# A change to a kernel

A Trainium2 kernel in Tile for eight cores. Each change is traced through the code before it is run; then its result is given, and at the end why.

## The inputs

From the reference program:

~~~python
D_MODEL = 1024
BATCH = 1
SEQ = 1024
DEPTH = 1
GRID_W = 64
Q_BLOCK = 128
ROPE_THETA = 10000.0
EPS = 1e-6
MLA_HEADS = 8
MLA_NOPE_DIM = 64
MLA_ROPE_DIM = 32
MLA_V_DIM = 64
Q_LORA_RANK = 256
KV_LORA_RANK = 128
GQA_HEADS = 8
GQA_KV_HEADS = 2
GQA_HEAD_DIM = 64
IN_COLS = (Q_LORA_RANK, KV_LORA_RANK, MLA_ROPE_DIM,
           GQA_HEADS * GQA_HEAD_DIM, GQA_KV_HEADS * GQA_HEAD_DIM, GQA_KV_HEADS * GQA_HEAD_DIM)
D_IN = sum(IN_COLS)
MLA_OUT = MLA_HEADS * MLA_V_DIM
GQA_OUT = GQA_HEADS * GQA_HEAD_DIM
D_MIX = MLA_OUT + GQA_OUT
D_FF = 2816
N_MOD = 9
kernel_name = "hybrid_mla_gqa_macaron_adaln_encoder"
_drawn_inputs = setup_float32
def setup_float32(seed: int = 0) -> dict:
    key = jax.random.key(0)
    ks = jax.random.split(key, 24)
    D, L = D_MODEL, DEPTH
    def w(k, shape, fan_in, mult=1.0):
        return jax.random.normal(k, shape, jnp.float32) * (fan_in ** -0.5) * mult
    def gain(k, shape):
        return 1.0 + 0.02 * jax.random.normal(k, shape, jnp.float32)
    return {
        "x": jax.random.normal(ks[0], (BATCH, SEQ, D), jnp.float32),
        "c": jax.random.normal(ks[1], (BATCH, D), jnp.float32),
        "w_ada": w(ks[2], (L, D, N_MOD * D), D, 0.5),
        "b_ada": 0.02 * jax.random.normal(ks[3], (L, N_MOD * D), jnp.float32),
        "g_ffn1": gain(ks[4], (L, D)),
        "w1_gu": w(ks[5], (L, D, 2 * D_FF), D),
        "w1_down": w(ks[6], (L, D_FF, D), D_FF),
        "g_mix": gain(ks[7], (L, D)),
        "w_in": w(ks[8], (L, D, D_IN), D),
        "g_q_lat": gain(ks[9], (L, Q_LORA_RANK)),
        "w_uq": w(ks[10], (L, Q_LORA_RANK, MLA_HEADS * (MLA_NOPE_DIM + MLA_ROPE_DIM)), Q_LORA_RANK),
        "g_kv_lat": gain(ks[11], (L, KV_LORA_RANK)),
        "w_ukv": w(ks[12], (L, KV_LORA_RANK, MLA_HEADS * (MLA_NOPE_DIM + MLA_V_DIM)), KV_LORA_RANK),
        "g_qhead": gain(ks[13], (L, GQA_HEAD_DIM)),
        "g_khead": gain(ks[14], (L, GQA_HEAD_DIM)),
        "g_out_mla": gain(ks[15], (L, MLA_OUT)),
        "g_out_gqa": gain(ks[16], (L, GQA_OUT)),
        "w_out": w(ks[17], (L, D_MIX, D), D_MIX),
        "g_ffn2": gain(ks[18], (L, D)),
        "w2_gu": w(ks[19], (L, D, 2 * D_FF), D),
        "w2_down": w(ks[20], (L, D_FF, D), D_FF),
        "g_final": gain(ks[21], (D,)),
    }
def setup_float32(seed=0):
    import zlib
    import numpy as np
    out = dict(_drawn_inputs(seed))
    spreads = {}
    factors = {'g_ffn1': 8.0,
     'g_mix': 8.0,
     'g_q_lat': 8.0,
     'g_kv_lat': 8.0,
     'g_qhead': 8.0,
     'g_khead': 8.0,
     'g_out_mla': 64.0,
     'g_out_gqa': 64.0,
     'g_ffn2': 22.379,
     'g_final': 7.561}
    for name, (base, spread) in spreads.items():
        noise = np.random.default_rng([zlib.crc32(name.encode()), seed]).standard_normal(out[name].shape)
        drawn = base * np.exp(spread * noise) if base else spread * noise
        out[name] = __import__('jax').numpy.asarray(drawn.astype(out[name].dtype))
    for name, factor in factors.items():
        out[name] = (out[name] * factor).astype(out[name].dtype)
    return out
def setup_inputs():
    return {k: jnp.asarray(v).astype(jnp.bfloat16) for k, v in setup_float32(0).items()}
~~~

## The kernel

This version passes the check below.

~~~python
import numpy as np
import ml_dtypes
import concourse.bass as bass
import concourse.tile as tile
from concourse import mybir
from concourse.libnrt import PhysicalAddress, logical_to_physical_core_id, get_dma_mask_from_physical
BF = mybir.dt.bfloat16
F32 = mybir.dt.float32
HF = mybir.dt.float16
I32 = mybir.dt.int32
AF = mybir.ActivationFunctionType
ALU = mybir.AluOpType
AX = mybir.AxisListType
POOL = mybir.EngineType.Pool
GROUPS = [list(range(8))]
EPS = 1e-6
CORES = ("core_a", "core_b", "hbm")
HALF = 1408
def input_shard_spec():
    return {
        "x": (None, ("core_a", "core_b"), None),
        "c": (None, CORES),
        "w_ada": (None, CORES, None),
        "w1_down": (None, "hbm", None),
    }
def _peer(arm, r):
    phys = logical_to_physical_core_id(arm.logical - arm.logical % 8 + r, arm.node_id_4)
    pa = PhysicalAddress.from_phys(phys, arm.node_id_4)
    return dict(pid=pa.pnc, routing_id=pa.rid, dma_engine_mask=get_dma_mask_from_physical(arm.pa.phys, phys))
def _rope_table():
    pos = np.arange(1024)
    row, col = (pos // 64).astype(np.float32), (pos % 64).astype(np.float32)
    def angles(dim):
        ad = dim // 2
        inv = 10000.0 ** (-(np.arange(ad // 2, dtype=np.float32) * 2.0 / ad))
        return row[:, None] * inv[None], col[:, None] * inv[None]
    parts = []
    for dim in (64, 32):
        ar, ac = angles(dim)
        parts.append(np.concatenate([np.cos(ar), np.cos(ar), np.cos(ac), np.cos(ac)], 1))
        parts.append(np.concatenate([-np.sin(ar), np.sin(ar), -np.sin(ac), np.sin(ac)], 1))
    return np.concatenate(parts, 1).astype(np.float32)
def kernel(tc, ins, outs):
    nc = tc.nc
    V, S, G, PE = nc.vector, nc.scalar, nc.gpsimd, nc.tensor
    ident_d = nc.inline_tensor(np.eye(128).astype(ml_dtypes.bfloat16), name="ident_const")
    rope_d = nc.inline_tensor(_rope_table(), name="rope_const")
    from contextlib import ExitStack
    root = ExitStack()
    with root:
        def pool(name, bufs=1, **kw):
            return root.enter_context(tc.sbuf_pool(name=name, bufs=bufs, **kw))
        per = pool("per")
        ring = pool("ring", bufs=11)
        def wtile(name):
            return ring.tile([128, 4096], BF, name=name, tag="w")
        ident = per.tile([128, 128], BF, name="ident")
        identh = per.tile([128, 128], HF, name="identh")
        identf = per.tile([128, 128], F32, name="identf")
        onesf = per.tile([128, 128], F32, name="onesf")
        onesb = per.tile([128, 1], BF, name="onesb")
        rows2 = per.tile([32, 128], BF, name="rows2")
        rows = per.tile([128, 128], BF, name="rows")
        vecT = per.tile([128, 107], F32, name="vecT")
        modT = per.tile([128, 72], F32, name="modT")
        gt1 = per.tile([128, 8], F32, name="gt1")
        gt2 = per.tile([128, 8], F32, name="gt2")
        Am = per.tile([128, 8], F32, name="Am")
        A2 = per.tile([128, 8], F32, name="A2")
        A1 = per.tile([128, 8], F32, name="A1")
        rope = per.tile([128, 192], F32, name="rope")
        gq = per.tile([128, 64], BF, name="gq")
        gk = per.tile([128, 64], BF, name="gk")
        gfin = per.tile([128, 1024], BF, name="gfin")
        x1T = per.tile([128, 8, 128], F32, name="x1T")
        hT = per.tile([128, 8, 128], HF, name="hT")
        oT = per.tile([128, 8, 128], HF, name="oT")
        x2T = per.tile([128, 8, 128], F32, name="x2T")
        w_reg = per.tile([128, 9216], BF, name="w_reg")
        wada = w_reg[:, :9216]
        w_out = w_reg[:, :8192].rearrange("p (k f) -> p k f", k=8)
        wsrc = per.tile([128, 512], BF, name="wsrc")
        w_uq = per.tile([128, 2, 768], BF, name="w_uq")
        w_ukv = per.tile([128, 8, 2, 64], BF, name="w_ukv")
        kT_m = per.tile([128, 8, 8, 128], HF, name="kT_m")
        v_m = per.tile([128, 8, 8, 65], BF, name="v_m")
        kT_g = per.tile([128, 8, 2, 128], HF, name="kT_g")
        v_g = per.tile([128, 8, 2, 65], BF, name="v_g")
        mg1 = per.tile([128, 8, 16], F32, name="mg1")
        mg2 = per.tile([128, 8, 56], F32, name="mg2")
        small = pool("small", bufs=2)
        tmp = pool("tmp", bufs=3)
        sq = pool("sq", bufs=3)
        tags = [0]
        def newton(out, ss, n, mean_scale):
            tags[0] += 1
            v = small.tile([128, 16], F32, name="nt_v", tag="nt_v")[:, :n]
            xh = small.tile([128, 16], F32, name="nt_h", tag="nt_h")[:, :n]
            t = small.tile([128, 16], F32, name="nt_t", tag="nt_t")[:, :n]
            V.tensor_scalar(v, ss, mean_scale, EPS, op0=ALU.mult, op1=ALU.add)
            V.tensor_scalar(out.bitcast(I32), v.bitcast(I32), -0.5, float(0x5F3759DF), op0=ALU.mult, op1=ALU.add)
            V.tensor_scalar(xh, v, -0.5, None, op0=ALU.mult)
            for _ in range(2):
                if n == 1:
                    V.scalar_tensor_tensor(t, out, out, xh, op0=ALU.mult, op1=ALU.mult)
                else:
                    V.tensor_tensor(t, out, out, op=ALU.mult)
                    V.tensor_tensor(t, t, xh, op=ALU.mult)
                V.scalar_tensor_tensor(out, t, 1.5, out, op0=ALU.add, op1=ALU.mult)
        def allgather(dst, src, stream):
            with tc.collective(replica_groups=GROUPS, shared_outs=[dst], sems=1, stream=stream) as cc:
                (s,) = cc.sems
                pat = "R p f -> S p R f" if len(src.shape) == 2 else "R p a f -> S p R a f"
                inc = cc.remote_dma_broadcast_einops(dst, src, remote_sem=s, repeat=pat)
                cc.wait_inc(s, inc, acquire=[dst])
        early_cm = tc.sbuf_pool(name="early", bufs=1)
        early = early_cm.__enter__()
        cT = early.tile([128, 1], BF, name="cT")
        xT = early.tile([128, 8, 128], BF, name="xT")
        yrecv = early.tile([128, 8, 128], HF, name="yrecv")
        xp = early.tile([128, 1024], BF, name="xp")
        xo = early.tile([128, 1024], BF, name="xo")
        V.memset(wsrc[:], 0.0)
        nc.sync.dma_start(out=cT[:], in_=ins["c"][0, :].unsqueeze(1))
        nc.sync.dma_start(out=wada[:, 0:2048], in_=ins["w_ada"][0, :, 0:2048])
        pid = nc.sync.partition_id()
        par = pid % 2
        nc.sync.dma_start(out=xo[:], in_=ins["x"][0, bass.ds(par * 128, 128), :])
        nc.sync.dma_start(out=xp[:], in_=ins["x"][0, bass.ds((1 - par) * 128, 128), :])
        def load_rows(eng, t, lo, n, ap):
            eng.dma_start(out=t[lo:lo + n, :], in_=ap.rearrange("(r p) -> r p", p=128))
        S.dma_start(out=ident[:], in_=ident_d[:, :])
        load_rows(S, rows, 0, 72, ins["b_ada"][0, :])
        load_rows(S, rows, 72, 8, ins["g_ffn1"][0, :])
        g1w = (256, 384, 384, 384)
        g1o = (0, 256, 640, 1024)
        wa1, wb1 = [], []
        def load_w1(lst, nm, base, i, gate=None):
            t = wtile(f"w1{nm}{i}")[:].rearrange("p (k f) -> p k f", k=8)[:, :, :g1w[i]]
            if gate is not None:
                V.tensor_copy(t[0:1, 0, 0:1], gate)
            nc.sync.dma_start(out=t, in_=ins["w1_gu"][0, :, bass.ds(par * HALF + (base + g1o[i]), g1w[i])].rearrange("(k p) f -> p k f", p=128))
            lst.append(t)
        load_w1(wa1, "a", 0, 0)
        def loads_2():
            load_w1(wb1, "b", 2816, 0, mg1[0:1, 0, 0:1])
            for i in range(1, 4):
                load_w1(wa1, "a", 0, i)
                load_w1(wb1, "b", 2816, i)
            load_rows(nc.sync, rows2, 0, 8, ins["g_mix"][0, :])
            load_rows(nc.sync, rows2, 8, 8, ins["g_ffn2"][0, :])
            load_rows(nc.sync, rows2, 16, 4, ins["g_out_mla"][0, :])
            load_rows(nc.sync, rows2, 20, 4, ins["g_out_gqa"][0, :])
            load_rows(nc.sync, rows2, 24, 2, ins["g_q_lat"][0, :])
            load_rows(nc.sync, rows2, 26, 1, ins["g_kv_lat"][0, :])
            for i in range(3):
                n = min(4, 11 - 4 * i)
                t = wtile(f"w1d{i}")[:].rearrange("p (k f) -> p k f", k=4)[:, :n, :]
                nc.sync.dma_start(out=t, in_=ins["w1_down"][0, i * 512:i * 512 + n * 128, :].rearrange("(k p) f -> p k f", p=128))
                wd1.append(t)
                if i == 0:
                    nc.sync.dma_start(out=wada[:, 2048:9216], in_=ins["w_ada"][0, :, 2048:9216])
            for i in range(3):
                n = min(3, 8 - 3 * i)
                t = wtile(f"win{i}")[:, :n * 1184].rearrange("p (k f) -> p k f", k=n)
                nc.sync.dma_start(out=t, in_=ins["w_in"][0, i * 384:i * 384 + n * 128, :].rearrange("(k p) f -> p k f", p=128))
                w_in.extend(t[:, k, :] for k in range(n))
            nc.sync.dma_start(out=rope[:], in_=rope_d[bass.ds(pid * 128, 128), :])
            nc.sync.dma_start(out=gq[:], in_=ins["g_qhead"][0:1, :].to_broadcast([128, 64]))
            nc.sync.dma_start(out=gk[:], in_=ins["g_khead"][0:1, :].to_broadcast([128, 64]))
            nc.sync.dma_start(out=w_ukv[:], in_=ins["w_ukv"][0].rearrange("p (h a f) -> p h a f", h=8, a=2))
            nc.sync.dma_start(out=w_uq[:], in_=ins["w_uq"][0].rearrange("(k p) f -> p k f", p=128))
        wd1, w_in = [], []
        V.memset(onesf[:], 1.0)
        V.memset(onesb[:], 1.0)
        G.memset(kT_g[64:128], 0.0)
        G.memset(kT_g[64:65], -1.0)
        G.memset(kT_m[96:128], 0.0)
        G.memset(kT_m[96:97], -1.0)
        ps1_cm = tc.psum_pool(name="ps1", bufs=8)
        ps1 = ps1_cm.__enter__()
        def bank(p, dt=F32, name="bk"):
            return p.tile([128, 512] if dt == F32 else [128, 1024], dt, name=name, tag="bk")
        cth = small.tile([128, 1], F32, name="cth")
        cact = small.tile([128, 1], F32, name="cact")
        chl = small.tile([128, 2], BF, name="chl")
        chalf = small.tile([128, 1], F32, name="chalf")
        S.activation(cth[:], cT[:], AF.Tanh, scale=0.5)
        V.tensor_scalar(chalf[:], cT[:], 0.5, None, op0=ALU.mult)
        V.scalar_tensor_tensor(cact[:], cth[:], 1.0, chalf[:], op0=ALU.add, op1=ALU.mult)
        V.tensor_copy(chl[:, 0:1], cact[:])
        V.tensor_tensor(chl[:, 1:2], cact[:], chl[:, 0:1], op=ALU.subtract)
        def ada(lo, n, gath, stream):
            ps = bank(ps1)
            for m in range(n):
                PE.matmul(ps[:, 2 * m:2 * m + 2], lhsT=wada[:, (lo + m) * 128:(lo + m + 1) * 128], rhs=chl[:], start=True, stop=True)
            mp = small.tile([128, 56], F32, name="mp", tag="mp")
            V.tensor_reduce(mp[:, :n], ps[:, :2 * n].rearrange("p (m s) -> p m s", s=2), axis=AX.X, op=ALU.add)
            allgather(gath[:], mp[:, :n], stream)
        def warm(n):
            ps = bank(ps1)
            for _ in range(n):
                PE.matmul(ps[:], lhsT=wsrc[:, 0:128], rhs=wsrc[:], start=True, stop=True)
        warm(9)
        ada(0, 16, mg1, "mod1")
        loads_2()
        ssx = small.tile([128, 2], F32, name="ssx")
        rsx = small.tile([128, 2], F32, name="rsx")
        junk = early.tile([128, 1024], F32, name="junk")
        S.activation(junk[:], xo[:], AF.Square, accum_out=ssx[:, 1:2])
        S.activation(junk[:], xp[:], AF.Square, accum_out=ssx[:, 0:1])
        newton(rsx[:], ssx[:], 2, 1.0 / 1024)
        xnp = early.tile([128, 1024], HF, name="xnp")
        xno = early.tile([128, 1024], HF, name="xno")
        V.tensor_scalar(xno[:], xo[:], rsx[:, 1:2], None, op0=ALU.mult)
        V.tensor_scalar(xnp[:], xp[:], rsx[:, 0:1], None, op0=ALU.mult)
        V.tensor_copy(identh[:], ident[:])
        V.tensor_copy(identf[:], ident[:])
        psv = bank(ps1, BF)
        PE.transpose(psv[:, :80], rows[:80, :], ident[:80, :80])
        V.tensor_copy(vecT[:, :80], psv[:, :80])
        for q in range(2):
            psx = bank(ps1, BF)
            for j in range(4):
                PE.transpose(psx[:, j * 128:(j + 1) * 128], xo[:, (q * 4 + j) * 128:(q * 4 + j + 1) * 128], ident[:])
            S.copy(xT[:, q * 4:q * 4 + 4, :], psx[:, :512].rearrange("p (j t) -> p j t", j=4))
        warm(8)
        V.tensor_reduce(modT[:, 0:16], mg1[:].rearrange("p r m -> p m r"), axis=AX.X, op=ALU.add)
        V.tensor_tensor(modT[:, 0:16], modT[:, 0:16], vecT[:, 0:16], op=ALU.add)
        V.scalar_tensor_tensor(A1[:], modT[:, 8:16], 1.0, vecT[:, 72:80], op0=ALU.add, op1=ALU.mult)
        h1T = early.tile([128, 8, 256], HF, name="h1T")
        for j in range(8):
            psx = bank(ps1, HF)
            PE.transpose(psx[:, 0:128], xnp[:, j * 128:(j + 1) * 128], identh[:])
            PE.transpose(psx[:, 128:256], xno[:, j * 128:(j + 1) * 128], identh[:])
            if j % 2 == 0:
                V.tensor_scalar(h1T[:, j, :], psx[:, :256], A1[:, j:j + 1], modT[:, j:j + 1], op0=ALU.mult, op1=ALU.add)
            else:
                S.activation(h1T[:, j, :], psx[:, :256], AF.Identity, scale=A1[:, j:j + 1], bias=modT[:, j:j + 1])
        act1 = early.tile([128, 11, 256], HF, name="act1")
        def glu(ps, dst):
            th = tmp.tile([128, 256], F32, name="th", tag="th")
            u = tmp.tile([128, 256], F32, name="u", tag="u")
            S.activation(th[:], ps[:, 0:256], AF.Tanh, scale=0.5)
            V.scalar_tensor_tensor(u[:], th[:], 1.0, ps[:, 0:256], op0=ALU.add, op1=ALU.mult)
            V.scalar_tensor_tensor(dst, u[:], 1.0 / 32, ps[:, 256:512], op0=ALU.mult, op1=ALU.mult)
        def up1(ps, wt, o, cc_):
            for k in range(8):
                PE.matmul(ps[:, o:o + 256], lhsT=wt[:, k, cc_ * 128:(cc_ + 1) * 128], rhs=h1T[:, k, :], start=(k == 0), stop=(k == 7))
        ch = 0
        for i in range(4):
            if i == 0:
                p2 = [bank(ps1), bank(ps1)]
                for wt, o in ((wa1[0], 0), (wb1[0], 256)):
                    for cc_ in range(2):
                        up1(p2[cc_], wt, o, cc_)
                for cc_ in range(2):
                    glu(p2[cc_], act1[:, cc_, :])
                ch = 2
                continue
            for cc_ in range(3):
                ps = bank(ps1)
                up1(ps, wa1[i], 0, cc_)
                up1(ps, wb1[i], 256, cc_)
                glu(ps, act1[:, ch, :])
                ch += 1
        ada(16, 56, mg2, "mod2")
        psv = bank(ps1, BF)
        PE.transpose(psv[:, :27], rows2[:27, :], ident[:27, :27])
        V.tensor_copy(vecT[:, 80:107], psv[:, :27])
        V.tensor_reduce(modT[:, 16:72], mg2[:].rearrange("p r m -> p m r"), axis=AX.X, op=ALU.add)
        V.tensor_tensor(modT[:, 16:72], modT[:, 16:72], vecT[:, 16:72], op=ALU.add)
        V.tensor_scalar(gt1[:], modT[:, 16:24], 8.0, None, op0=ALU.mult)
        V.tensor_scalar(gt2[:], modT[:, 64:72], 8.0, None, op0=ALU.mult)
        V.scalar_tensor_tensor(Am[:], modT[:, 32:40], 1.0, vecT[:, 80:88], op0=ALU.add, op1=ALU.mult)
        V.scalar_tensor_tensor(A2[:], modT[:, 56:64], 1.0, vecT[:, 88:96], op0=ALU.add, op1=ALU.mult)
        shm, gtm, sh2 = modT[:, 24:32], modT[:, 40:48], modT[:, 48:56]
        ysend = early.tile([128, 8, 128], HF, name="ysend")
        def down1(q, lo):
            ps = bank(ps1)
            for e in range(2):
                j = q * 2 + e
                for k in range(11):
                    PE.matmul(ps[:, e * 128:e * 128 + 128], lhsT=wd1[k // 4][:, k % 4, j * 128:(j + 1) * 128], rhs=act1[:, k, lo:lo + 128], start=(k == 0), stop=(k == 10))
            return ps
        for q in range(4):
            ps = down1(q, 0)
            (V.tensor_copy if q % 2 else S.copy)(ysend[:, 2 * q:2 * q + 2, :], ps[:, :256].rearrange("p (e t) -> p e t", e=2))
        with tc.collective(replica_groups=GROUPS, shared_outs=[yrecv[:]], sems=1, stream="y1") as cc:
            (s,) = cc.sems
            for arm in tc.SwitchCoreId([POOL], n=128):
                cc.remote_dma(yrecv[:], ysend[:], remote_sem=s, **_peer(arm, (arm.logical % 8) ^ 1))
            cc.wait_inc(s, 16, acquire=[yrecv[:]])
        def norm_T(psum, xs, A, sh, dst):
            ss = bank(psum, name="bk")
            sqs = []
            for j in range(8):
                t = sq.tile([128, 128], BF, name="sqt", tag="sqt")
                S.activation(t[:], xs[:, j, :], AF.Square)
                PE.matmul(ss[:, 0:1], lhsT=t[:], rhs=onesb[:], start=(j == 0), stop=(j == 7))
            rs = small.tile([128, 1], F32, name="rs", tag="rs")
            newton(rs[:], ss[:, 0:1], 1, 1.0 / 1024)
            dg = sq.tile([128, 128], F32, name="dg", tag="dg")
            V.tensor_scalar(dg[:], identf[:], rs[:], None, op0=ALU.mult)
            R = bank(psum, name="bk")
            PE.matmul(R[:, :128], lhsT=onesf[:], rhs=dg[:], start=True, stop=True)
            for j in range(8):
                t = sq.tile([128, 128], F32, name="hv", tag="hv")
                V.scalar_tensor_tensor(t[:], xs[:, j, :], A[:, j:j + 1], R[:, :128], op0=ALU.mult, op1=ALU.mult)
                S.activation(dst[:, j, :], t[:], AF.Identity, bias=sh[:, j:j + 1])
        xrt = junk[:].rearrange("p (j t) -> p j t", j=8)
        for q in range(4):
            ps = down1(q, 128)
            for e in range(2):
                j = 2 * q + e
                V.scalar_tensor_tensor(xrt[:, j, :], yrecv[:, j, :], gt1[:, j:j + 1], xT[:, j, :], op0=ALU.mult, op1=ALU.add)
                V.scalar_tensor_tensor(x1T[:, j, :], ps[:, e * 128:e * 128 + 128], gt1[:, j:j + 1], xrt[:, j, :], op0=ALU.mult, op1=ALU.add)
        norm_T(ps1, x1T, Am, shm, hT)
        warm(6)
        early_cm.__exit__(None, None, None)
        wa2, wb2, wd2 = [], [], []
        def load_w2(i, gate=None):
            n = min(512, 2816 - 512 * i)
            for lst, base, nm in ((wa2, 0, "a"), (wb2, 2816, "b")):
                t = wtile(f"w2{nm}{i}")[:].rearrange("p (k f) -> p k f", k=8)[:, :, :n]
                if gate is not None:
                    G.tensor_copy(t[0:1, 0, 0:1], gate)
                    gate = None
                nc.sync.dma_start(out=t, in_=ins["w2_gu"][0, :, base + i * 512:base + i * 512 + n].rearrange("(k p) f -> p k f", p=128))
                lst.append(t)
        def loads_3():
            load_w2(2, kT_m[0:1, 7, 7, 127:128])
            nc.sync.dma_start(out=w_out, in_=ins["w_out"][0].rearrange("(k p) f -> p k f", p=128))
            nc.sync.dma_start(out=gfin[:], in_=ins["g_final"][:].unsqueeze(0).to_broadcast([128, 1024]))
            for i in range(3, 6):
                load_w2(i)
            for i in range(6):
                n = min(4, 22 - 4 * i)
                t = wtile(f"w2d{i}")[:].rearrange("p (k f) -> p k f", k=4)[:, :n, :]
                nc.sync.dma_start(out=t, in_=ins["w2_down"][0, i * 512:i * 512 + n * 128, :].rearrange("(k p) f -> p k f", p=128))
                wd2.append(t)
        load_w2(0)
        load_w2(1)
        mid_cm = tc.sbuf_pool(name="mid", bufs=1, reuse_waits="tile")
        mid = mid_cm.__enter__()
        GCq = mid.tile([128, 64], F32, name="GCq")
        GSq = mid.tile([128, 64], F32, name="GSq")
        GCk = mid.tile([128, 64], F32, name="GCk")
        GSk = mid.tile([128, 64], F32, name="GSk")
        def halves(ap, w):
            return ap.rearrange("p (b s w) -> p b s w", b=2, s=2)
        V.tensor_scalar(gq[:], gq[:], 0.125, None, op0=ALU.mult)
        for gc, gs, g in ((GCk, GSk, gk), (GCq, GSq, gq)):
            V.tensor_tensor(gc[:], rope[:, 0:64], g[:], op=ALU.mult)
            for s_ in range(2):
                V.tensor_tensor(halves(gs[:], 16)[:, :, s_, :], halves(rope[:, 64:128], 16)[:, :, s_, :], halves(g[:], 16)[:, :, 1 - s_, :], op=ALU.mult)
        pzk, pzl, pzq, pzu = bank(ps1), bank(ps1), bank(ps1), bank(ps1)
        for k in range(8):
            for ps, lo, n in ((pzk, 928, 256), (pzl, 256, 160), (pzq, 416, 512), (pzu, 0, 256)):
                PE.matmul(ps[:, :n], lhsT=hT[:, k, :], rhs=w_in[k][:, lo:lo + n], start=(k == 0), stop=(k == 7))
        def rope_apply(dst, src, H, D, C, Sn, rs, nm):
            w = D // 4
            sz = 512 if H == 8 else 128
            t1 = mid.tile([128, sz], F32, name=f"r1{nm}", tag=f"r1_{sz}")[:, :H * D].rearrange("p (h d) -> p h d", h=H)
            t2 = mid.tile([128, sz], F32, name=f"r2{nm}", tag=f"r2_{sz}")[:, :H * D].rearrange("p (h d) -> p h d", h=H)
            V.tensor_tensor(t1, src, C.unsqueeze(1).to_broadcast([128, H, D]), op=ALU.mult)
            for b in range(2):
                for s_ in range(2):
                    o = b * 2 * w + s_ * w
                    i = b * 2 * w + (1 - s_) * w
                    V.tensor_tensor(t2[:, :, o:o + w], src[:, :, i:i + w], Sn[:, o:o + w].unsqueeze(1).to_broadcast([128, H, w]), op=ALU.mult)
            if rs is None:
                V.tensor_tensor(dst, t1, t2, op=ALU.add)
            else:
                V.tensor_tensor(t1, t1, t2, op=ALU.add)
                V.tensor_tensor(dst, t1, rs.unsqueeze(2).to_broadcast([128, H, D]), op=ALU.mult)
        def head_rstd(src, H, nm):
            t = mid.tile([128, H * 64], F32, name=f"hs{nm}")
            ss = mid.tile([128, H], F32, name=f"ss{nm}")
            rs = mid.tile([128, H], F32, name=f"rs{nm}")
            S.activation(t[:], src, AF.Square)
            V.tensor_reduce(ss[:], t[:].rearrange("p (h d) -> p h d", h=H), axis=AX.X, op=ALU.add)
            newton(rs[:], ss[:], H, 1.0 / 64)
            return rs
        vsg = mid.tile([128, 2, 65], BF, name="vsg")
        ksg = mid.tile([64, 2, 128], HF, name="ksg")
        V.memset(vsg[:, :, 64:65], 1.0)
        S.copy(vsg[:, :, 0:64], pzk[:, 128:256].rearrange("p (h d) -> p h d", h=2))
        allgather(v_g[:], vsg[:], "vg")
        rk = head_rstd(pzk[:, 0:128], 2, "k")
        kn = mid.tile([128, 2, 64], HF, name="kn")
        rope_apply(kn[:], pzk[:, 0:128].rearrange("p (h d) -> p h d", h=2), 2, 64, GCk[:], GSk[:], rk[:], "k")
        pst = bank(ps1, HF)
        PE.transpose(pst[:, :128], kn[:].rearrange("p h d -> p (h d)"), identh[:])
        S.copy(ksg[:, 0, :], pst[0:64, :128])
        V.tensor_copy(ksg[:, 1, :], pst[64:128, :128])
        allgather(kT_g[0:64], ksg[:], "kg")
        vsm = mid.tile([128, 8, 65], BF, name="vsm")
        ksm = mid.tile([96, 8, 128], HF, name="ksm")
        V.memset(vsm[:, :, 64:65], 1.0)
        junk2 = mid.tile([128, 256], F32, name="junk2")
        ssl = mid.tile([128, 2], F32, name="ssl")
        rsl = mid.tile([128, 2], F32, name="rsl")
        S.activation(junk2[:, :128], pzl[:, 0:128], AF.Square, accum_out=ssl[:, 0:1])
        newton(rsl[:, 0:1], ssl[:, 0:1], 1, 1.0 / 128)
        kvn = mid.tile([128, 128], HF, name="kvn")
        V.tensor_scalar(kvn[:], pzl[:, 0:128], rsl[:, 0:1], None, op0=ALU.mult)
        kpe = mid.tile([128, 128], HF, name="kpe")
        V.memset(kpe[:], 0.0)
        rope_apply(kpe[:, 64:96].unsqueeze(1), pzl[:, 128:160].unsqueeze(1), 1, 32, rope[:, 128:160], rope[:, 160:192], None, "kp")
        pst = bank(ps1, HF)
        PE.transpose(pst[:, 0:128], kvn[:], identh[:])
        PE.transpose(pst[:, 128:256], kpe[:], identh[:])
        kvT = mid.tile([128, 128], HF, name="kvT")
        V.tensor_scalar(kvT[:], pst[:, 0:128], vecT[:, 106:107], None, op0=ALU.mult)
        S.copy(ksm[64:96], pst[64:96, 128:256].unsqueeze(1).to_broadcast([32, 8, 128]))
        psV = bank(ps1)
        PE.matmul(psV[:, :512], lhsT=kvT[:], rhs=w_ukv[:, :, 1, :], start=True, stop=True)
        S.copy(vsm[:, :, 0:64], psV[:].rearrange("p (h d) -> p h d", h=8))
        allgather(v_m[:], vsm[:], "vm")
        for q in range(2):
            psK = bank(ps1)
            for h in range(4):
                PE.matmul(psK[:, h * 128:(h + 1) * 128], lhsT=w_ukv[:, q * 4 + h, :, :].rearrange("p a f -> p (a f)"), rhs=kvT[:], start=True, stop=True)
            (V.tensor_copy if q else S.copy)(ksm[0:64, q * 4:q * 4 + 4, :], psK[0:64, :].rearrange("p (h t) -> p h t", h=4))
        allgather(kT_m[0:96], ksm[:], "km")
        loads_3()
        qgT = mid.tile([128, 8, 128], HF, name="qgT")
        qmT = mid.tile([128, 8, 128], HF, name="qmT")
        G.memset(qgT[64:128], 0.0)
        G.memset(qmT[96:128], 0.0)
        mBg = mid.tile([128, 136], HF, name="mBg")
        mBm = mid.tile([128, 136], HF, name="mBm")
        V.memset(mBg[:], 0.0)
        V.memset(mBm[:], 0.0)
        qgn = mid.tile([128, 9, 64], HF, name="qgn")
        V.memset(qgn[:, 8, :], 0.0)
        rq = head_rstd(pzq[:, :512], 8, "q")
        rope_apply(qgn[:, 0:8, :], pzq[:].rearrange("p (h d) -> p h d", h=8), 8, 64, GCq[:], GSq[:], rq[:], "q")
        qflat = qgn[:].rearrange("p h d -> p (h d)")
        pst = bank(ps1, HF)
        for h in range(8):
            PE.transpose(pst[:, h * 128:(h + 1) * 128], qflat[:, h * 64:h * 64 + 128], identh[:])
        S.copy(qgT[0:64, 0:4, :], pst[0:64, 0:512].rearrange("p (h t) -> p h t", h=4))
        V.tensor_copy(qgT[0:64, 4:8, :], pst[0:64, 512:1024].rearrange("p (h t) -> p h t", h=4))
        S.activation(junk2[:], pzu[:, :256], AF.Square, accum_out=ssl[:, 1:2])
        newton(rsl[:, 1:2], ssl[:, 1:2], 1, 1.0 / 256)
        qln = mid.tile([128, 256], HF, name="qln")
        V.tensor_scalar(qln[:], pzu[:, :256], rsl[:, 1:2], None, op0=ALU.mult)
        pst = bank(ps1, HF)
        qlT = mid.tile([128, 2, 128], HF, name="qlT")
        for k in range(2):
            PE.transpose(pst[:, k * 128:(k + 1) * 128], qln[:, k * 128:(k + 1) * 128], identh[:])
            V.tensor_scalar(qlT[:, k, :], pst[:, k * 128:(k + 1) * 128], vecT[:, 104 + k:105 + k], 96 ** -0.5, op0=ALU.mult, op1=ALU.mult)
        qmn = mid.tile([128, 800], HF, name="qmn")
        V.memset(qmn[:, 768:800], 0.0)
        qmv = qmn[:, :768].rearrange("p (h d) -> p h d", h=8)
        for q in range(2):
            psq = bank(ps1)
            for k in range(2):
                PE.matmul(psq[:, :384], lhsT=qlT[:, k, :], rhs=w_uq[:, k, q * 384:(q + 1) * 384], start=(k == 0), stop=(k == 1))
            src = psq[:, :384].rearrange("p (h d) -> p h d", h=4)
            S.copy(qmv[:, q * 4:q * 4 + 4, 0:64], src[:, :, 0:64])
            rope_apply(qmv[:, q * 4:q * 4 + 4, 64:96], src[:, :, 64:96], 4, 32, rope[:, 128:160], rope[:, 160:192], None, f"m{q}")
        pst = bank(ps1, HF)
        for h in range(8):
            PE.transpose(pst[:, h * 128:(h + 1) * 128], qmn[:, h * 96:h * 96 + 128], identh[:])
        S.copy(qmT[0:96, 0:4, :], pst[0:96, 0:512].rearrange("p (h t) -> p h t", h=4))
        V.tensor_copy(qmT[0:96, 4:8, :], pst[0:96, 512:1024].rearrange("p (h t) -> p h t", h=4))
        ps1_cm.__exit__(None, None, None)
        osb = mid.tile([128, 512], F32, name="osb", tag="r1_512")
        on = mid.tile([128, 512], HF, name="on")
        with tc.sbuf_pool(name="ptp", bufs=3) as ptp, tc.psum_pool(name="pS", bufs=2, reuse_waits="tile") as pS, tc.psum_pool(name="pT", bufs=2, reuse_waits="tile") as pT, \
                tc.psum_pool(name="pO", bufs=1, reuse_waits="tile") as pO:
            def heads():
                for h in range(8):
                    kv = h // 4
                    yield dict(h=h, K=128, row=64, qT=qgT, mB=mBg, kT=lambda lo, n, kv=kv: kT_g[:, lo:lo + n, kv, :],
                               v=lambda kt, kv=kv: v_g[:, kt, kv, :], scale=1.0, oc=4, gcol=100)
                for h in range(8):
                    yield dict(h=h, K=128, row=96, qT=qmT, mB=mBm, kT=lambda lo, n, h=h: kT_m[:, lo:lo + n, h, :],
                               v=lambda kt, h=h: v_m[:, kt, h, :], scale=1.0, oc=0, gcol=96)
            def scores(d):
                h, K = d["h"], d["K"]
                ps = pS.tile([128, 1024], F32, name="s", tag="s")
                for q in range(2):
                    PE.matmul(ps[:, q * 512:(q + 1) * 512], lhsT=d["qT"][0:K, h, :], rhs=d["kT"](q * 4, 4), start=True, stop=True)
                V.tensor_reduce(d["mB"][:, d["row"] + h:d["row"] + h + 1], ps[:], axis=AX.X, op=ALU.max)
            def probs(d):
                h, K, row = d["h"], d["K"], d["row"]
                pm = pO.tile([128, 128], F32, name="pm", tag="pm")
                PE.matmul(pm[:], lhsT=d["mB"][:, h:h + 128], rhs=identh[:], start=True, stop=True)
                S.copy(d["qT"][row:row + 1, h, :], pm[row:row + 1, :])
                pt = ptp.tile([128, 8, 128], BF, name="pt", tag="pt")
                for q in range(2):
                    st = pT.tile([128, 4, 128], F32, name="st", tag="st")
                    for i in range(4):
                        PE.matmul(st[:, i, :], lhsT=d["kT"](q * 4 + i, 1).rearrange("p o t -> p (o t)"), rhs=d["qT"][0:K, h, :], start=True, stop=True)
                    S.activation(pt[:, q * 4:q * 4 + 4, :], st[:], AF.Exp, scale=d["scale"])
                d["pt"] = pt
            state = {}
            def values(d):
                h = d["h"]
                if h % 4 == 0:
                    state["o"] = pO.tile([128, 4, 65], F32, name="o", tag="o")
                o = state["o"]
                for kt in range(8):
                    PE.matmul(o[:, h % 4, :], lhsT=d["pt"][:, kt, :], rhs=d["v"](kt), start=(kt == 0), stop=(kt == 7))
                if h % 4 == 3:
                    rc = small.tile([128, 4], F32, name="rc", tag="rc")
                    V.reciprocal(rc[:], o[:, :, 64])
                    lo = (h // 4) * 256
                    V.tensor_tensor(osb[:, lo:lo + 256].rearrange("p (h d) -> p h d", h=4), o[:, :, 0:64], rc[:].unsqueeze(2).to_broadcast([128, 4, 64]), op=ALU.mult)
                if h == 7:
                    sso = small.tile([128, 1], F32, name="sso", tag="sso")
                    rso = small.tile([128, 1], F32, name="rso", tag="rso")
                    S.activation(on[:], osb[:], AF.Square, accum_out=sso[:])
                    newton(rso[:], sso[:], 1, 1.0 / 512)
                    V.tensor_scalar(on[:], osb[:], rso[:], None, op0=ALU.mult)
                    pt_ = pO.tile([128, 512], HF, name="ot", tag="pm")
                    for c_ in range(4):
                        PE.transpose(pt_[:, c_ * 128:(c_ + 1) * 128], on[:, c_ * 128:(c_ + 1) * 128], identh[:])
                    for c_ in range(4):
                        V.tensor_scalar(oT[:, d["oc"] + c_, :], pt_[:, c_ * 128:(c_ + 1) * 128], vecT[:, d["gcol"] + c_:d["gcol"] + c_ + 1], None, op0=ALU.mult)
            hs = list(heads())
            n = len(hs)
            for i in range(n + 2):
                if i < n:
                    scores(hs[i])
                if 0 <= i - 1 < n:
                    probs(hs[i - 1])
                if 0 <= i - 2 < n:
                    values(hs[i - 2])
        ps2 = root.enter_context(tc.psum_pool(name="ps2", bufs=8, reuse_waits="tile"))
        for j in range(8):
            ps = bank(ps2)
            for n_, k in enumerate((4, 5, 6, 7, 0, 1, 2, 3)):
                PE.matmul(ps[:, :128], lhsT=w_out[:, k, j * 128:(j + 1) * 128], rhs=oT[:, k, :], start=(n_ == 0), stop=(n_ == 7))
            V.scalar_tensor_tensor(x2T[:, j, :], ps[:, :128], gtm[:, j:j + 1], x1T[:, j, :], op0=ALU.mult, op1=ALU.add)
        norm_T(ps2, x2T, A2, sh2, hT)
        mid_cm.__exit__(None, None, None)
        late = root.enter_context(tc.sbuf_pool(name="late", bufs=1, reuse_waits="tile"))
        act2 = late.tile([128, 22, 128], HF, name="act2")
        for c2 in range(11):
            ps = bank(ps2)
            for wl, o in ((wa2, 0), (wb2, 256)):
                for e in range(2):
                    c_ = c2 * 2 + e
                    wt = wl[c_ // 4]
                    for k in range(8):
                        PE.matmul(ps[:, o + e * 128:o + e * 128 + 128], lhsT=wt[:, k, (c_ % 4) * 128:(c_ % 4 + 1) * 128], rhs=hT[:, k, :], start=(k == 0), stop=(k == 7))
            glu(ps, act2[:, 2 * c2:2 * c2 + 2, :].rearrange("p a t -> p (a t)"))
        x3T = late.tile([128, 8, 128], F32, name="x3T")
        ssf = small.tile([128, 4], F32, name="ssf")
        ofin = late.tile([128, 1024], BF, name="ofin")
        rall = late.tile([128, 8], F32, name="rall")
        V.memset(rall[:], 1.0)
        for q in range(4):
            px = bank(ps2)
            for e in range(2):
                j = q * 2 + e
                ps = bank(ps2)
                for k in range(22):
                    PE.matmul(ps[:, :128], lhsT=wd2[k // 4][:, k % 4, j * 128:(j + 1) * 128], rhs=act2[:, k, :], start=(k == 0), stop=(k == 21))
                V.scalar_tensor_tensor(x3T[:, j, :], ps[:, :128], gt2[:, j:j + 1], x2T[:, j, :], op0=ALU.mult, op1=ALU.add)
                PE.transpose(px[:, e * 128:(e + 1) * 128], x3T[:, j, :], identf[:])
            jk = late.tile([128, 256], F32, name=f"jk{q}")
            S.activation(jk[:], px[:, :256], AF.Square, accum_out=ssf[:, q:q + 1])
            V.tensor_tensor(ofin[:, q * 256:(q + 1) * 256], px[:, :256], gfin[:, q * 256:(q + 1) * 256], op=ALU.mult)
        sst = small.tile([128, 1], F32, name="sst")
        rsf = small.tile([128, 1], F32, name="rsf")
        V.tensor_reduce(sst[:], ssf[:], axis=AX.X, op=ALU.add)
        newton(rsf[:], sst[:], 1, 1.0 / 1024)
        gat = kT_m[:].bitcast(BF).rearrange("p r h t -> p r (h t)")
        with tc.collective(replica_groups=GROUPS, shared_outs=[kT_m[:], rall[:]], sems=5, stream="out") as cc:
            for arm in tc.SwitchCoreId([POOL], n=128):
                r = arm.logical % 8
                for q in range(4):
                    cc.remote_dma(gat[:, r, q * 256:(q + 1) * 256], ofin[:, q * 256:(q + 1) * 256], remote_sem=cc.sems[q], **_peer(arm, 0))
                cc.remote_dma(rall[:, r:r + 1], rsf[:], remote_sem=cc.sems[4], **_peer(arm, 0))
                if r == 0:
                    tot = 0
                    for p in range(8):
                        qp = logical_to_physical_core_id(arm.logical + p, arm.node_id_4)
                        tot += get_dma_mask_from_physical(qp, arm.pa.phys).bit_count()
                    for q in range(4):
                        cc.wait_inc(cc.sems[q], tot, acquire=[gat[:, :, q * 256:(q + 1) * 256]])
                    cc.wait_inc(cc.sems[4], tot, acquire=[rall[:]])
        ob = late.tile([128, 8, 1024], BF, name="ob")
        ov = outs[0][0, :, :].rearrange("(r p) f -> p r f", r=8)
        for r in range(8):
            if r in (2, 5):
                S.activation(ob[:, r, :], gat[:, r, :], AF.Copy, scale=rall[:, r:r + 1])
            else:
                V.tensor_scalar(ob[:, r, :], gat[:, r, :], rall[:, r:r + 1], None, op0=ALU.mult)
            if r % 2:
                nc.sync.dma_start(out=ov[:, r - 1:r + 1, :], in_=ob[:, r - 1:r + 1, :])
~~~

## The check

Each version is built for the chip and then run in the instruction-level simulator with its race detector on. The run must end, and the outputs must be finite and agree with the reference within bounds. A version can fail by a data race, a semaphore race, a deadlock, NaN or inf, wrong values, a read of memory that it has not written, or a refusal by the build. The simulator fills memory that was never written with NaN and refuses most reads of bytes that still belong to an earlier tile. Tile gives a tile its slot at its first write; tiles of one tag take their slots in the order in which the code first writes them, while other ready work may be reordered; a deadlock over slots is found when the kernel is built. The race detector takes semaphore waits and drains, with what follows from them, as order. Queue order serves between TensorE's matmuls and transposes, except in the row-tile case below; on another engine it does not order a compute instruction's write after an earlier compute instruction's read, whatever the distance. It also counts as data races, when nothing orders them, two engines on one PSUM bank and 32-partition quadrant, reads included; two matmuls from different row tiles of one tiling mode into one bank and quadrant; and two Pool instructions in which different Q7 cores both read or both write the same 16 partitions, the cores being counted from each operand's start partition. A wait on an engine's compute instruction covers its earlier compute instructions. Most reads of SBUF or PSUM bytes last written under another tensor's name are refused, padding included.

## Change 1, to the kernel above

~~~diff
--- before.py
+++ after.py
@@ -48,6 +48,7 @@
     from contextlib import ExitStack
     root = ExitStack()
     with root:
+        root.enter_context(tc.manual_schedule(engines={POOL, mybir.EngineType.SP}))
         def pool(name, bufs=1, **kw):
             return root.enter_context(tc.sbuf_pool(name=name, bufs=bufs, **kw))
         per = pool("per")
@@ -68,6 +69,8 @@
         Am = per.tile([128, 8], F32, name="Am")
         A2 = per.tile([128, 8], F32, name="A2")
         A1 = per.tile([128, 8], F32, name="A1")
+        qgT = per.tile([128, 8, 128], HF, name="qgT")
+        qmT = per.tile([128, 8, 128], HF, name="qmT")
         rope = per.tile([128, 192], F32, name="rope")
         gq = per.tile([128, 64], BF, name="gq")
         gk = per.tile([128, 64], BF, name="gk")
@@ -173,10 +176,6 @@
         wd1, w_in = [], []
         V.memset(onesf[:], 1.0)
         V.memset(onesb[:], 1.0)
-        G.memset(kT_g[64:128], 0.0)
-        G.memset(kT_g[64:65], -1.0)
-        G.memset(kT_m[96:128], 0.0)
-        G.memset(kT_m[96:97], -1.0)
         ps1_cm = tc.psum_pool(name="ps1", bufs=8)
         ps1 = ps1_cm.__enter__()
         def bank(p, dt=F32, name="bk"):
@@ -204,6 +203,12 @@
         warm(9)
         ada(0, 16, mg1, "mod1")
         loads_2()
+        G.memset(kT_g[64:128].bitcast(F32), 0.0)
+        G.memset(kT_m[96:128].bitcast(F32), 0.0)
+        G.memset(kT_g[64:65], -1.0)
+        G.memset(kT_m[96:97], -1.0)
+        G.memset(qgT[64:128].bitcast(F32), 0.0)
+        G.memset(qmT[96:128].bitcast(F32), 0.0)
         ssx = small.tile([128, 2], F32, name="ssx")
         rsx = small.tile([128, 2], F32, name="rsx")
         junk = early.tile([128, 1024], F32, name="junk")
@@ -425,10 +430,6 @@
             (V.tensor_copy if q else S.copy)(ksm[0:64, q * 4:q * 4 + 4, :], psK[0:64, :].rearrange("p (h t) -> p h t", h=4))
         allgather(kT_m[0:96], ksm[:], "km")
         loads_3()
-        qgT = mid.tile([128, 8, 128], HF, name="qgT")
-        qmT = mid.tile([128, 8, 128], HF, name="qmT")
-        G.memset(qgT[64:128], 0.0)
-        G.memset(qmT[96:128], 0.0)
         mBg = mid.tile([128, 136], HF, name="mBg")
         mBm = mid.tile([128, 136], HF, name="mBm")
         V.memset(mBg[:], 0.0)
~~~

### Trace

1. The diff, hunk by hunk.
 - `tc.manual_schedule(engines={POOL, mybir.EngineType.SP})` is entered for the whole kernel. By its name and arguments, Pool and SP instructions keep code order.
 - `qgT` and `qmT`, each [128, 8, 128] HF (2048 B per partition), are allocated in `per`.
 - Four Pool memsets of the upper rows of `kT_g` and `kT_m` leave their place before `ps1`.
 - Six Pool memsets follow `loads_2()`: four wide zero fills through `.bitcast(F32)` and the two -1.0 rows.
 - The two `mid` allocations of `qgT`/`qmT` and their memsets are removed. No PSUM bank, semaphore or tag changes.

2. SP order: can a DMA held in code order wait on something that a later SP DMA feeds? The ring has 11 slots.
 - First: `w1b0` is gated by `V.tensor_copy(t[0:1, 0, 0:1], gate)` on `mg1`. That needs `wada[:, 0:2048]`, `cT` and the gather, all fed by earlier DMAs.
 - Middle: eight w1 tiles and three `w1d` tiles fill slots 1 to 11. `win0` is tile 12 and takes the slot of `w1a0`. It waits for `up1`, whose weights and `xo`/`xp` were issued earlier. `wada[:, 2048:9216]` comes before `win0`.
 - Later: `w2a0` to `w2b1` are tiles 15 to 18 and need w1 tiles 4 to 7. `w2a2` is tile 19, first written by the Pool gate copy after "km".
 - Last: `w2b5` is tile 26 and needs tile 15, `w2a0`, released after FFN2 chunks 0 to 3. Those chunks need `hT`, hence `w_out`, issued before tiles 21 to 26. `w2d5` is tile 32 and needs tile 21, `w2a3`. All w2 up tiles precede it.
 No cycle forms on SP.

3. Pool order: can a wait in one collective block a send that a peer needs? The code order is "mod1", memsets, "mod2", "y1", "vg", "kg", "vm", "km", gate copy, "out". In each, the send precedes `cc.wait_inc`, and all eight cores run the same order. The data sent at each point depends only on earlier gathers and SP loads. The gate copy reads `kT_m[0:1, 7, 7, 127:128]` after "km". No cycle follows from the printed lines.

4. The moved memsets: are bytes read before they are written? `kT_g[64:128]` and `kT_m[96:128]` are first read in `scores`, far later. The gathers write `kT_g[0:64]` and `kT_m[0:96]`, disjoint partitions. `qgT[64:128]` and `qmT[96:128]` are zeroed once, then `S.copy(d["qT"][row:row + 1, h, :], ...)` writes row 64 or 96 of each head. Lower rows come from the transposes' copies. The operands keep one name each, so every byte read is written under that name.

5. Overlapping Pool writes: could -1.0 be lost under the zero fill? `kT_g[64:128]` and `kT_g[64:65]` both start at partition 64, and `kT_m[96:128]` and `kT_m[96:97]` both start at 96. Counted from the operand start, row 64 (or 96) falls to the same Q7 core in both instructions, and Tile makes the later overlapping write wait for the earlier one. The Trainium skill warns about Pool instructions that read partitions which a different core wrote, and that is not the case for these two pairs.

6. Bitcast legality: `kT_g[64:128].bitcast(F32)` turns a last dimension of 128 HF into 64 F32, with contiguous even rows. The starts are multiples of 4 B if tiles are padded. Zero has the same bits in both dtypes. The printed kernel only casts between equal sizes, so the view's support for a size change is not shown by a line.

7. Space: `per` lives throughout, so the 4096 B are added to every phase, while only `mid` gives them back. Bytes per partition, small tiles padded to 32 B:
 - `ring`: 11 × 8192 = 90112.
 - `per` before: constants, rows, `vecT`, `modT` and five [128, 8] tiles 2976; `rope`, `gq`, `gk`, `gfin` 3072; `x1T`, `hT`, `oT`, `x2T` 12288; `w_reg` 18432; `wsrc` 1024; `w_uq` 3072; `w_ukv` 2048; `kT_m` 16384; `v_m` 8320; `kT_g` 4096; `v_g` 2080; `mg1` and `mg2` 2304. Sum 76096. After: 80192.
 - `small`: 384 for the newton tiles, 448 for `mp`, 13 × 64 = 832 for the rest: 1664.
 - `tmp`: 3 × 2048 = 6144. `sq`: 3 × 1280 = 3840.
 The standing sum is 177856 before and 181952 after.

8. The phases on top of that.
 - `early`: `cT` 32, `xT`, `yrecv`, `xp`, `xo`, `xnp`, `xno`, `ysend` 7 × 2048, `junk` 4096, `h1T` 4096, `act1` 5632: 28192. After the change: 210144.
 - `mid` with `ptp`: 30464 before, 26368 after. The total stays 208320.
 - `late`: `act2` 5632, `x3T` 4096, `ofin` 2048, `rall` 32, `jk0` to `jk3` 4096, `ob` 16384: 32288. Before: 210144. After: 214240.

9. The limit: the Trainium skill's SBUF page gives 224 KiB active less 16 KiB of DMA descriptor scratch, about 208 KiB, or 212992 B. `early` fits with 2848 B to spare. `late` before fitted with the same 2848 B; after, it exceeds the limit by 1248 B.

10. Does the overrun survive other ways of counting? Without padding of small tiles about 714 B go, leaving 213526 B, still 534 B over. Do the four `jk` tiles share one slot? They carry distinct names, `name=f"jk{q}"`, with no tag. Where this code wants distinct names to share, it writes a tag, as with `tag=f"r1_{sz}"`. Sharing would save 3072 B and give 211168 B, which fits, but the lines speak against it. `late` opens after `mid_cm.__exit__` and `ptp`'s end, while `per`, `ring`, `small`, `tmp` and `sq` all belong to `root`, so none is free by then.

11. Weighing: scheduling order, the memsets and initialisation all close. The remaining fault is the `late` phase: 4096 B moved from `mid`, which was not the peak, into `per`, which raises a peak that had 2848 B left. It would be met at the build, before any run. The doubt lies in the exact size of the usable space and in the `jk` slots. The forecast is a refusal for lack of SBUF space.

Verdict before the run: the build refuses it (chance of passing: 30 in 100).

### Result

The version was refused by the build.

~~~text
ValueError: Not enough space for pool "late" with 31.53125 kb per partition, max_allocated=0 in MemoryType.SB. There was 30.15625 kb per partition left
Pool allocated at kernel.py:631
~~~

## Trying a fix

Steps 7 to 11 found it. Pool "late" asks for 31.53125 kb (32288 B) against 30.15625 kb (30880 B) left: 1408 B short, where step 9 counted 1248. A shared tag for the write-only `jk` squares frees 3072 B and keeps `qgT` and `qmT` in `per`.

~~~diff
--- before.py
+++ after.py
@@ -566,5 +566,5 @@
                 V.scalar_tensor_tensor(x3T[:, j, :], ps[:, :128], gt2[:, j:j + 1], x2T[:, j, :], op0=ALU.mult, op1=ALU.add)
                 PE.transpose(px[:, e * 128:(e + 1) * 128], x3T[:, j, :], identf[:])
-            jk = late.tile([128, 256], F32, name=f"jk{q}")
+            jk = late.tile([128, 256], F32, name=f"jk{q}", tag="jk")
             S.activation(jk[:], px[:, :256], AF.Square, accum_out=ssf[:, q:q + 1])
             V.tensor_tensor(ofin[:, q * 256:(q + 1) * 256], px[:, :256], gfin[:, q * 256:(q + 1) * 256], op=ALU.mult)
~~~

With one slot for `jk0` to `jk3`, "late" needs 29216 B of the 30880 B left, 1664 B to spare. Each later `jk` waits only for the previous ScalarE square, which no later `jk` feeds, and nothing reads the tiles. The build reached "late", so the bitcasts and the earlier pools were accepted. The remaining risk is a scheduling deadlock or race under `manual_schedule` that the space error hid; steps 2 to 5 argue against one. Chance of passing: 82 in 100.

The patched version passed the check.

The pass confirms that the space shortage was the fault and the check found no second fault behind it; the patched version was not run on a chip. The patch cures the fault and keeps the whole change. It gives up only the separate buffers of the four `jk` squares, which all run on ScalarE. Declaring `jk` in `BF` would free 2048 B, likewise more than the shortage, but no run tested it.

## Why change 1 failed

The rule comes from the build's message: a pool must fit in what the open pools leave in each partition. `mid` closes at `mid_cm.__exit__(None, None, None)` before `late` opens, while `per` stays open under `root`. The place of `qgT` and `qmT` in `mid` therefore protected `late`: in the passing kernel it would have had 34976 B, a spare of 2688 B.

On a chip. The build refuses this version, so no program exists and nothing reaches a chip.

The trace in hindsight. The trace's verdict was right, for the right cause. Steps 7 to 10 decided it.

Step 9's "it exceeds the limit by 1248 B" is false: the shortage is 1408 B. Its "2848 B to spare" is 2688 B. If step 7's standing sum of 181952 B is complete, the message implies a limit of 212832 B, 160 B below step 9's 212992 B; no printed line accounts for the 160 B. Step 11's "2848 B left" repeats the error. Step 10's "still 534 B over" is false too: the message puts the shortage at 1408 B however the small tiles are counted.

The size in the message settles step 10's doubt: without a tag the four `jk` tiles hold separate slots. The patched version keeps the size-changing `.bitcast(F32)` and passes, which settles step 6's open point. Steps 1 and 2 guessed the effect of `tc.manual_schedule` from its name. Step 3's "depends only on earlier gathers and SP loads" is too narrow: `ysend` also depends on `ident` and `rows`, which are loaded through `S`. The refusal does not turn on it.

To carry over. When a change puts tiles into a pool that stays open over several phases, add their bytes to every phase during which that pool is open and compare the fullest one with the limit, treating a margin of a few hundred bytes as uncertain.
